# A change to a kernel

A Trainium2 kernel in raw Bass. Each change is traced through the code before it is run; then its result is given, and at the end why.

## The inputs

From the reference program:

~~~python
D_MODEL = 1024
BATCH = 1
SEQ = 128
DEPTH = 1
DEC_BATCH = 1
DEC_SEQ = 1024
PAST_LEN = 256
GRID_W = 64
GLA_HEADS = 4
GLA_DV = (D_MODEL // 2) // GLA_HEADS
GLA_DK = GLA_DV // 2
GLA_GATE_RANK = 16
GLA_GATE_NORM = 16.0
GLA_CHUNK = 64
HEAD_DIM = 64
ATT_HEADS = (D_MODEL // 2) // HEAD_DIM
KV_HEADS = ATT_HEADS // 4
Q_BLOCK = 128
ROPE_THETA = 10000.0
ROPE_AXIS_PAIRS = HEAD_DIM // 4
N_EXPERTS = 32
TOP_K = 4
EXPERT_FF = D_MODEL
SWIGLU_LIMIT = 7.0
SWIGLU_ALPHA = 1.702
RMS_EPS = 1e-6
SPLIT_SIZES = (GLA_HEADS * GLA_DK, GLA_HEADS * GLA_DK, GLA_HEADS * GLA_DV, GLA_HEADS * GLA_DV,
               GLA_GATE_RANK, GLA_GATE_RANK,
               ATT_HEADS * HEAD_DIM, KV_HEADS * HEAD_DIM, KV_HEADS * HEAD_DIM)
D_IN = sum(SPLIT_SIZES)
D_MIX = GLA_HEADS * GLA_DV + ATT_HEADS * HEAD_DIM
kernel_name = "hybrid_gla_gqa_moe_diffusion_step"
~~~

The reference program's inputs, by name, type and shape:

~~~text
x_prompt: float32 [1, 128, 1024]
x_sample: float32 [1, 1024, 1024]
c: float32 [1, 1024]
cache_k: float32 [1, 1, 256, 2, 64]
cache_v: float32 [1, 1, 256, 2, 64]
state_gla_fwd: float32 [1, 1, 4, 64, 128]
state_gla_bwd: float32 [1, 1, 4, 64, 128]
c_ctx: float32 [1024]
w_ada: float32 [1, 1024, 6144]
b_ada: float32 [1, 6144]
norm_mix: float32 [1, 1024]
w_in: float32 [1, 1024, 2336]
w_gate_f: float32 [1, 16, 256]
b_gate_f: float32 [1, 256]
w_gate_b: float32 [1, 16, 256]
b_gate_b: float32 [1, 256]
gla_norm: float32 [1, 128]
q_norm: float32 [1, 64]
k_norm: float32 [1, 64]
w_out: float32 [1, 1024, 1024]
norm_ffn: float32 [1, 1024]
w_router: float32 [1, 1024, 32]
b_router: float32 [1, 32]
w_gu: float32 [1, 32, 1024, 2048]
b_gu: float32 [1, 32, 2048]
w_down: float32 [1, 32, 1024, 1024]
b_down: float32 [1, 32, 1024]
final_norm: float32 [1024]
~~~

## The kernel

This version passes the check below. Parts that the changes do not touch are left out, as marked.

~~~python
import math
import itertools
import concourse.bass as bass
from concourse import mybir
from contextlib import ExitStack, contextmanager
P = 128
class Chain:
    def __init__(self, eng, sem):
        self.eng, self.sem, self.base, self.n = eng, sem, 0, 0
    def start(self, base=0):
        self.base, self.n = base, 0
    def link(self, ins):
# ... lines 13 to 15 left out
def trunk_kernel(nc, t_in, t_out):
    F32, I32, U32 = mybir.dt.float32, mybir.dt.int32, mybir.dt.uint32
    ALU, ACT, AX = mybir.AluOpType, mybir.ActivationFunctionType, mybir.AxisListType
    ds = bass.ds
# ... lines 20 to 23 left out
    TOK = NT * P
    DIN = t_in["w_in"].shape[2]
    HD = t_in["q_norm"].shape[1]
# ... lines 27 to 30 left out
    NE = t_in["w_router"].shape[2]
# ... lines 32 to 34 left out
    H = 512
    KEYS = (NS + NC) * P
    C_LR, C_QB, C_KB = 1536, 1568, 2080
    LISTW = TOK
    PADS = P
    UNIT = 64
# ... lines 41 to 43 left out
    MAX_UNITS = TOK * TOPK // UNIT + NE
    BF = mybir.dt.bfloat16
    hid = lambda name, shape, dt=F32: nc.dram_tensor(name, shape, dt, kind="Internal").ap()
    mod_d = hid("mod_rows", (2, 6, DM))
    x1_d = hid("x_after_mixing", (TOK, DM))
    h2_d = hid("expert_inputs", ((TOK + PADS) * 2, DM), BF)
    moe_d = hid("expert_sums", (TOK + PADS, DM))
    moe_halves = moe_d.rearrange("t (h c) -> (t h) c", h=2)
    list_d = hid("expert_lists", (NE * LISTW, 4), I32)
    bias_d = hid("bias_parts", (NE, 6, 3, H), BF)
# ... lines 54 to 59 left out
    def spread(row, n=P):
        return row.rearrange("(o n) -> o n", o=1).broadcast_to([n, row.shape[0]])
    ctx = ExitStack()
    with ctx:
        W = 53200
        AR = ctx.enter_context(nc.sbuf_tensor("arena", [P, W], F32))
        PS = ctx.enter_context(nc.psum_tensor("psum", [P, 8 * H], F32))
        sems = {}
        def sem(name):
            if name not in sems:
                sems[name] = nc.alloc_semaphore(name=name)
            return sems[name]
        @contextmanager
        def stage(keep):
            with nc.Block() as block:
                yield block
            held_on = "ident_in listed_out listed_in gathered added_up".split()
# ... lines 77 to 84 left out
        def ar(at, n, rows=P, r0=0):
            assert at + n <= W
            return AR[r0:r0 + rows, at:at + n]
        def r3(ap, a):
            return ap.rearrange("p (a b) -> p a b", a=a)
        qkT = r3(ar(0, 4 * TOK), 4)
        v_all = r3(ar(4608, NT * H), NT)
        ga_all = r3(ar(9216, NT * H), NT)
        qaT = r3(ar(13824, 4 * TOK), 4)
        kaT = ar(18432, TOK + NC * P)
        va = r3(ar(19840, (NT + NC) * P), NT + NC)
        lrT = ar(21248, TOK, 2 * RANK)
# ... lines 97 to 115 left out
        def sm(n, rows=P):
            so[0] += n
            assert so[0] <= 52736
            return ar(so[0] - n, n, rows)
        to = [52736]
        def kept(n, rows=P):
            to[0] += n
            return ar(to[0] - n, n, rows)
        ident = kept(P)
        identb = kept(P // 2).bitcast(BF)
        pickrow = kept(4 * UNIT // 2).bitcast(BF)
        RING_A = [r3(ar(4608 + 4096 * i, 4096), KT) for i in range(4)]
        crow = ar(0, P, 2 * KT)
        scT = kept(2 * KT)
# ... lines 130 to 134 left out
        braw = ar(40832, 2048, NE)
        bparts = [ar(at, 1024, NE).bitcast(BF) for at in (42880, 43904, 35200)]
# ... lines 137 to 150 left out
        seen = ar(50048, H).bitcast(I32)
        scP, sel, keep = ar(50688, 32 * KT), ar(50944, 2), ar(50948, H)
        osq = ar(40320, H)
        oattT = r3(ar(36224, 4 * TOK), 4)
        qst = ar(45184, H)
        pr = [ar(45696 + 2 * KEYS * i, 2 * KEYS) for i in range(2)]
        pT = [ar(at, 2 * KEYS) for at in (22400, 6144)]
# ... lines 158 to 170 left out
        w_rt = r3(ar(48128, KT * NE), KT)
        h2s = ar(6144, DM).bitcast(BF)
        spares = r3(ar(51072, TOPK * NE), TOPK)
# ... lines 174 to 176 left out
        w_lo = [[ar(slot(p, c), 1024).bitcast(BF) for c in range(CHUNKS)] for p in range(2)]
        w_hi = [[ar(slot(p, c - 2) + 1024, 1024).bitcast(BF) for c in range(CHUNKS)] for p in range(2)]
        xg, xT = ar(0, H).bitcast(BF), ar(H, H).bitcast(BF)
        gsig, uact = ar(2 * H, H), ar(3 * H, H)
# ... lines 181 to 187 stand in the diff
        ys = [ar(26112 + DM * i, DM) for i in range(NT)]
        yf = [ar(3584 + DM * i, DM) for i in range(4)]
        ssG, msqG, rstdG = (ar(H + 16 * i, NT) for i in range(3))
        LR1 = 2 * RANK + 1
        WG = [ar(at, 2 * P, LR1) for at in (19584, 20992)]
        lrT1 = ar(21248, TOK, LR1)
        negh = kept(10)
        ss, msq, rstd = kept(1), kept(1), kept(1)
# ... lines 196 to 200 left out
        top8i = sm(8).bitcast(U32)
        gsum, gcp, ntop = sm(1), sm(1), sm(1)
        slotf, sloti = sm(4), sm(4).bitcast(I32)
        ent = sm(4 * TOPK).bitcast(I32)
        logit, brt, picked, pickedsum, place, expert, spare = (sm(NE) for _ in range(7))
        tokid = kept(2 * NT + 1)
        padid = tokid[:, 2 * NT:2 * NT + 1]
        cnti, ntl, tstartf = sm(NE).bitcast(I32), sm(NE), sm(NE)
# ... lines 209 to 214 stand in the diff
        def bc(ap, n):
            p_, a_ = ap.shape
            return ap.unsqueeze(2).broadcast_to([p_, a_, n])
        def wait(eng, sem_, value):
            eng.wait_ge(sem_, value)
            if not isinstance(value, int):
                eng.wait_ge(sem("ident_in"), 16)
        def settle(eng, steps):
            eng.sem_inc(sem(steps), 1)
        ADA1 = (2, 3, 0, 1)
        W_PIECES = ((C_LR, 32 + H), (C_KB, 2 * P), (0, H), (512, H), (1024, H))
        with stage("pads_out gate_w_in") as block:
            def tiles(eng, body):
                body(0, 0, 1, False)
                with eng.Fori(0, NS // 2) as i:
# ... lines 230 to 232 left out
            def _(sp):
# ... lines 234 to 244 left out
                def load(g, slot, src_tile):
                    wait(sp, sem("x_transposed"), g - 1)
                    sp.dma_start(xs[slot], x_lat[ds(src_tile * P, P), :]).then_inc(sem(f"x_in{slot}"), 16)
                    wait(sp, sem("rotated"), g - 1)
                    sp.dma_start(rope[slot], t_in["rope"][ds(src_tile * P, P), :]).then_inc(sem(f"rope_in{slot}"), 16)
# ... lines 250 to 257 left out
                with sp.Fori(0, NS // 2 - 1) as i:
# ... lines 259 to 264 left out
            def _(act):
# ... lines 266 to 276 left out
                act.dma_start(nw[:, 0:HD], spread(t_in["q_norm"][0])).then_inc(sem("norms_in"), 16)
                act.dma_start(nw[:, HD:2 * HD], spread(t_in["k_norm"][0])).then_inc(sem("norms_in"), 16)
                act.dma_start(gn, spread(t_in["gla_norm"][0])).then_inc(sem("norms_in"), 16)
# ... lines 280 to 286 stand in the diff
                        act.wait_ge(sem("mod1_summed"), 2 * i + k + 1)
                        nc.scalar.activation(mods[1][:, ADA1[i] * H:(ADA1[i] + 1) * H], bank(6 + k), ACT.Copy).then_inc(sem("shift_kept"), 1)
                act.dma_start(list_d.rearrange("(p a) w -> p (a w)", p=P), t_in["list_pads"].rearrange("(p a) w -> p (a w)", p=P)).then_inc(sem("pads_out"), 16)
                def body(g, b, n, latent):
                    nb, nn = 1 - b, (n if b == 0 else n + 1)
                    wait(act, sem(f"x_in{nb}"), nn * 16)
                    wait(act, sem("x_normed"), g + 1)
                    nc.scalar.activation(xjunk, xs[nb], ACT.Square, accum_out=ss).then_inc(sem("x_squared"), 1)
                    wait(act, sem("proj_qb"), g + 1)
                    wait(act, sem("rotated"), g)
                    nc.scalar.activation(sq[:, 0:H], bank(2), ACT.Square).then_inc(sem("qb_squared"), 1)
                    wait(act, sem("proj_kv"), g + 1)
                    wait(act, sem("lr_transposed"), g)
                    nc.scalar.activation(lrs, bank(3, 32), ACT.Copy).then_inc(sem("lr_staged"), 1)
                    nc.scalar.activation(va[:, ds(g, 1), :], bank(3, P, 32 + P).unsqueeze(1), ACT.Copy).then_inc(sem("va_kept"), 1)
                    nc.scalar.activation(sq[:, H:H + P], bank(3, P, 32), ACT.Square).then_inc(sem("kb_squared"), 1)
                    wait(act, sem("x_transposed"), g + 2)
                    wait(act, sem("proj_ga"), g)
                    nc.scalar.activation(hT[nb], PS[:, 0:DM], ACT.Copy).then_inc(sem("hT_ready"), 1)
                    wait(act, sem("proj_qk"), g + 1)
                    wait(act, sem("qk_transposed"), g)
                    nc.scalar.activation(qks, bank(4), ACT.Copy).then_inc(sem("qk_staged"), 1)
                    wait(act, sem("qk_transposed"), g + 1)
                    nc.scalar.activation(qkT[:, :, ds(g * P, P)], r3(bank(7), 4), ACT.Copy).then_inc(sem("qkT_kept"), 1)
                    wait(act, sem("proj_ga"), g + 1)
                    wait(act, sem("ga_kept"), g)
                    nc.scalar.activation(sg, bank(6), ACT.Sigmoid).then_inc(sem("ga_sig"), 1)
                    wait(act, sem("lr_transposed"), g + 1)
                    nc.scalar.activation(kaT[:, ds(g * P, P)], bank(7, P), ACT.Copy)
                    nc.scalar.activation(lrT[:, ds(g * P, P)], PS[0:32, 7 * H + P:7 * H + 2 * P], ACT.Copy).then_inc(sem("lrT_kept"), 1)
# ... lines 317 to 320 left out
            def _(pool):
# ... lines 322 to 339 left out
                pool.wait_ge(sem("norms_in"), 16 * 8)
                def body(g, b, n, latent):
                    norm_x(g + 2)
                    wait(pool, sem("qk_mean"), g + 1)
                    nc.gpsimd.tensor_tensor(rq, vq, negh, ALU.pow).then_inc(sem("qk_rstd"), 1)
                    wait(pool, sem("qk_scaled"), g + 1)
                    wait(pool, sem("rotated"), g)
                    for lo, m, half in ((0, NH, 0), (H, NKV, 1)):
                        nc.gpsimd.tensor_tensor(r3(qw[:, lo:lo + m * HD], m), r3(qn[:, lo:lo + m * HD], m),
                                                nw[:, half * HD:half * HD + HD].unsqueeze(1).broadcast_to([P, m, HD]),
                                                ALU.mult).then_inc(sem("qk_weighted"), 1)
                    if latent:
                        wait(pool, sem("qk_weighted"), g * 2 + 2)
                        wait(pool, sem(f"rope_in{b}"), (n if b else n - 1) * 16)
                        S2 = rope[b][:, HD:2 * HD]
                        pairs = lambda ap, o: ap.rearrange("p (h c two) -> p h c two", h=NH + NKV, two=2)[:, :, :, o]
                        for o in range(2):
                            nc.gpsimd.tensor_tensor(pairs(qn, o), pairs(qw, 1 - o),
                                                    S2.rearrange("p (c two) -> p c two", two=2)[:, :, o].unsqueeze(1)
                                                    .broadcast_to([P, NH + NKV, HD // 2]),
                                                    ALU.mult).then_inc(sem("swapped"), 1)
                    wait(pool, sem("ga_kept"), g + 1)
                    gg = ga_all[:, ds(g, 1), :].rearrange("p a (h c) -> p (a h) c", h=GH)
                    nc.gpsimd.tensor_tensor(gg, gg, gn.unsqueeze(1).broadcast_to([P, GH, DV]), ALU.mult).then_inc(sem("ga_done"), 1)
                tiles(pool, body)
            @block.vector
            def _(dve):
# ... lines 367 to 378 left out
                def scale_keep(i):
                    for k, mods in enumerate((mAc, mA)):
                        at = slice((ADA1[i] - 2) * H, (ADA1[i] - 1) * H)
                        dve.wait_ge(sem("mod1_summed"), 2 * i + k + 1)
                        nc.vector.scalar_tensor_tensor(mods[0][:, at], bank(6 + k), 1.0, nrow[:, at], ALU.add, ALU.mult).then_inc(sem("scale_kept"), 1)
# ... lines 384 to 401 left out
                def body(g, b, n, latent):
                    own.start(g * 3 if latent else 1)
                    norm_x(g + 1, 1 - b, None, mA)
                    wait(dve, sem("kb_squared"), g + 1)
                    own.link(nc.vector.tensor_reduce(ssq, r3(sq, NH + NKV), AX.X, ALU.add))
                    nc.vector.tensor_scalar(vq, ssq, 1.0 / HD, EPS, ALU.mult, ALU.add).then_inc(sem("qk_mean"), 1)
                    wait(dve, sem("qk_rstd"), g + 1)
                    nc.vector.tensor_tensor(r3(qn[:, 0:H], NH), r3(bank(2), NH), bc(rq[:, 0:NH], HD), ALU.mult).then_inc(sem("q_scaled"), 1)
                    nc.vector.tensor_tensor(r3(qn[:, H:H + P], NKV), r3(bank(3, P, 32), NKV), bc(rq[:, NH:NH + NKV], HD),
                                            ALU.mult).then_inc(sem("qk_scaled"), 1)
                    if latent:
                        C2 = rope[b][:, 0:HD]
                        wait(dve, sem("qk_weighted"), g * 2 + 2)
                        wait(dve, sem(f"rope_in{b}"), (n if b else n - 1) * 16)
                        own.link(nc.vector.tensor_tensor(r3(sq, NH + NKV), r3(qw, NH + NKV),
                                                         C2.unsqueeze(1).broadcast_to([P, NH + NKV, HD]), ALU.mult))
                        wait(dve, sem("swapped"), g * 2)
                        wait(dve, sem("lr_transposed"), g)
                        dve.wait_ge(sem("out_kv"), 32)
                        nc.vector.tensor_tensor(by_head(qr, "r v"), by_head(sq, "v r"), by_head(qn, "v r"), ALU.add)
                        nc.vector.tensor_tensor(qr[:, H:H + P], sq[:, H:H + P], qn[:, H:H + P], ALU.add).then_inc(sem("rotated"), 1)
                    else:
                        dve.wait_ge(sem("qk_weighted"), 2)
                        nc.vector.tensor_copy(by_head(qr, "r v"), by_head(qw, "v r"))
                        nc.vector.tensor_copy(qr[:, H:H + P], qw[:, H:H + P]).then_inc(sem("rotated"), 1)
                    wait(dve, sem("qa_transposed"), g + 1)
                    nc.vector.tensor_copy(qaT[:, :, ds(g * P, P)], r3(bank(7), 4)).then_inc(sem("qaT_kept"), 1)
                    wait(dve, sem("proj_va"), g + 1)
                    nc.vector.tensor_copy(v_all[:, ds(g, 1), :], bank(5).unsqueeze(1)).then_inc(sem("v_kept"), 1)
                    wait(dve, sem("ga_sig"), g + 1)
                    nc.vector.tensor_tensor(ga_all[:, ds(g, 1), :], bank(6).unsqueeze(1), sg.unsqueeze(1), ALU.mult).then_inc(sem("ga_kept"), 1)
# ... lines 433 to 519 left out
        with stage("pads_out cache_in") as block:
            @block.sync
            def _(sp):
# ... lines 523 to 533 left out
                def rows(n):
# ... lines 535 to 568 left out
            def _(act):
# ... lines 570 to 574 left out
                def log(i):
                    act.wait_ge(sem("z_exp"), i + 1)
                    nc.scalar.activation(ag[i], ag[i], ACT.Ln, bias=1.0).then_inc(sem("ln_made"), 1)
# ... lines 578 to 754 left out
            def _(pe):
# ... lines 756 to 796 left out
                def score(s):
# ... lines 798 to 800 left out
                    for u in range(4):
                        for half in range(2):
                            rows = slice(64 * half, 64 * half + 64)
# ... lines 804 to 806 left out
                def mix(s):
# ... lines 808 to 812 left out
                    for q in range(2):
                        out = lambda half: bank(o_bank(s) + half, P, q * P)
                        if s:
                            for u in (q, 2 + q):
                                for half in range(2):
                                    rows = slice(64 * half, 64 * half + 64)
# ... lines 819 to 846 left out
        SCALE = float(HD) ** -0.5
        RG = NH // NKV
# ... lines 849 to 866 left out
        with stage("pads_out mE_in w_out_in") as block:
            @block.sync
            def _(sp):
# ... lines 870 to 875 left out
                for v in range(NKV):
                    rows = t_in["w_out"][0, H + v * RG * HD:H + (v + 1) * RG * HD, :].rearrange("(r d) n -> d r n", d=HD)
                    sp.dma_start(w_out[heads_rows(v), KT // 2:KT, :], rows).then_inc(sem("w_out_in"), 16)
                for k, (x0, x1) in enumerate(((0, 4), (4, 6))):
# ... lines 880 to 882 left out
                    for i in range(3):
                        sp.wait_ge(sem("bias_part"), 3 * k + i + 1)
                        sp.dma_start(bias_d[:, x0:x1, i, :], bparts[i][:, 0:(x1 - x0) * H].rearrange("e (x c) -> e x c", x=x1 - x0)).then_inc(sem(f"bias_out{i}"), 16)
# ... lines 886 to 889 left out
                sp.dma_start(h2_d[2 * TOK:2 * (TOK + PADS), :].rearrange("(p h) c -> p (h c)", h=2).rearrange("p (a c) -> p a c", a=KT),
                             zeros.bitcast(BF).unsqueeze(1).broadcast_to([P, KT, 2 * P])).then_inc(sem("zeros_out"), 16)
# ... lines 892 to 895 left out
            def _(pool):
                def q_slices(g, n):
                    for r in range(RG):
                        if n is not None:
                            wait(pool, sem("scored"), n * 3 + r * 3 + 3)
                        nc.gpsimd.tensor_copy(qst[:, r * P:(r + 1) * P], qaT[:, r, ds(g * P, P)]).then_inc(sem("q_staged"), 1)
# ... lines 902 to 920 left out
            def _(act):
                def exps(n, r, between=None):
                    for v in range(NKV):
                        at = v * RG + r
# ... lines 925 to 927 left out
                        nc.scalar.activation(pr[r % 2][:, v * KEYS:(v + 1) * KEYS], PS[:, v * KEYS:(v + 1) * KEYS], ACT.Exp,
                                             bias=nmx[:, at:at + 1], scale=SCALE, accum_out=rs[:, at:at + 1]).then_inc(sem("exp_made"), 1)
                act.wait_ge(sem("kcT_made"), 1)
                nc.scalar.activation(kaT[:, TOK:TOK + NC * P], bank(O_BANK, NC * P), ACT.Copy).then_inc(sem("kcT_kept"), 1)
# ... lines 932 to 955 left out
            def _(dve):
# ... lines 957 to 975 left out
                def close(g, mixed):
                    wait(dve, sem("mixed"), mixed)
                    wait(dve, sem("share_kept"), g + 1)
                    nc.vector.tensor_tensor(oattT[:, :, ds(g * P, P)], r3(bank(O_BANK), RG), r3(share, RG), ALU.mult).then_inc(sem("norm_done"), 1)
# ... lines 980 to 1008 left out
            def _(pe):
# ... lines 1010 to 1029 left out
                def spread_shares(shares):
                    for r in range(RG):
                        for v in range(NKV):
                            at = v * RG + r
# ... lines 1034 to 1117 left out
        with stage(" ".join(arrived(0, c) for c in range(EARLY))) as block:
            @block.sync
            def _(sp):
                def tile(g, x_src):
# ... lines 1122 to 1128 left out
                    sp.dma_start(x1_d[ds(g * P, P), :], x1).then_inc(sem("x1_out"), 16)
                    wait(sp, sem("h2_split"), g + 1)
                    sp.dma_start(h2_d[ds(g * (2 * P), 2 * P), :].rearrange("(p h) c -> p (h c)", h=2), h2s).then_inc(sem("h2_out"), 16)
# ... lines 1132 to 1137 left out
            def _(act):
# ... lines 1139 to 1155 left out
                def gates_exp(b):
                    wait(act, sem("top_made"), b + 1)
                    nc.scalar.activation(exg, top8[:, 0:TOPK], ACT.Exp, bias=ntop, accum_out=gsum).then_inc(sem("gates_exp"), 1)
# ... lines 1159 to 1162 left out
                def body(g, b=None):
                    b = g % 2 if b is None else b
                    turned_h2(g - 1)
                    if not isinstance(g, int) or g < LATE:
                        turned_mix(g + 1, 1 - b)
                    square(g)
                    gates_exp(g - 1)
                    h2_hi(g)
# ... lines 1171 to 1174 left out
            def _(pool):
                pool.wait_ge(sem("pads_out"), 16)
                def stage_mix(g, b):
                    wait(pool, sem("mix_transposed"), g)
                    nc.gpsimd.tensor_copy(mixs, ga_all[:, ds(g, 1), :].rearrange("p o c -> p (o c)")).then_inc(sem("mix_staged"), 1)
                    if not isinstance(g, int) or g >= 2:
                        wait(pool, sem("projected"), g - 1)
                    nc.gpsimd.tensor_copy(r3(mixT[b][:, H:2 * H], 4), oattT[:, :, ds(g * P, P)]).then_inc(sem("attT_made"), 1)
# ... lines 1183 to 1185 left out
                def scatter(b):
                    wait(pool, sem("entries_made"), b + 1)
                    settle(pool, "pool_steps")
                    for k in range(TOPK):
                        pool.indirect_dma_start(out=list_d, out_offset=bass.IndirectOffsetOnAxis(ap=sloti[:, k:k + 1].bitcast(U32), axis=0),
                                                in_=ent[:, 4 * k:4 * k + 4], in_offset=None).then_inc(sem("listed_out"), 16)
# ... lines 1192 to 1194 left out
                def body(g, b=None):
                    b = g % 2 if b is None else b
                    if not isinstance(g, int) or g < LATE:
                        stage_mix(g + 1, 1 - b)
                    if not isinstance(g, int) or g >= 2:
                        scatter(g - 2)
                    norm(g)
# ... lines 1202 to 1206 left out
            def _(dve):
# ... lines 1208 to 1263 left out
                def body(g, b=None):
                    entered = not isinstance(g, int) or g >= 2
                    own.start(NORM_LINKS + (g - 1) * (NORM_LINKS + PICK_LINKS) + ((g - 2) * ENTER_LINKS if entered else 0))
                    if entered:
                        enter(g - 2)
                    front(g)
                    pick(g - 1)
                    norm(g)
                    assert own.n == NORM_LINKS + PICK_LINKS + ENTER_LINKS * entered, own.n
# ... lines 1273 to 1282 left out
                own.link(nc.vector.tensor_tensor_scan(tstartf, ones[:, 0:NE], ntl, 0.0, ALU.mult, ALU.add))
                nc.vector.tensor_copy(tstart[:, 1:NE + 1], tstartf).then_inc(sem("tiles_known"), 1)
                nc.vector.tensor_scalar(tlast, tstartf, -1.0, None, ALU.add).then_inc(sem("tiles_known"), 1)
            @block.tensor
            def _(pe):
# ... lines 1288 to 1311 left out
                def route(b):
                    wait(pe, sem("h2T_made"), b + 1)
                    wait(pe, sem("top_made"), b)
                    for j in range(KT):
                        last = nc.tensor.matmul(bank(6, NE), h2T[:, j * P:(j + 1) * P], w_rt[:, j, :], start=(j == 0), stop=(j == KT - 1))
                    last.then_inc(sem("routed"), 1)
                def rank(b):
                    wait(pe, sem("picked_made"), b + 1)
                    wait(pe, sem("entries_made"), b)
                    nc.tensor.matmul(bank(7, NE), upper, picked, start=True, stop=False)
                    nc.tensor.matmul(bank(7, NE), ones, pickedsum, start=False, stop=True).then_inc(sem("placed"), 1)
# ... lines 1323 to 1327 left out
                def body(g, b=None):
                    b = g % 2 if b is None else b
                    project(g, 0, b)
                    if not isinstance(g, int) or g >= 2:
                        rank(g - 2)
                    turn_h2(g - 1)
                    if not isinstance(g, int) or g < LATE:
                        turn_mix(g + 1)
                    project(g, 1, b)
                    route(g - 1)
# ... lines 1338 to 1343 left out
                nc.tensor.matmul(bank(6, NE), ones, pickedsum, start=True, stop=True).then_inc(sem("counted"), 1)
        def bound(eng, e):
            return eng.value_load(tstart[0:1, ds(e, 1)], min_val=0, max_val=MAX_UNITS)
        def last_unit(eng, e):
            return eng.value_load(tlast[0:1, ds(e, 1)], min_val=0, max_val=MAX_UNITS)
        def experts(eng, expert):
            expert(0, 0)
            with eng.Fori(0, (NE - 2) // 2) as i:
                expert(i * 2 + 1, 1)
                expert(i * 2 + 2, 0)
            expert(NE - 1, 1)
        def final(e):
            return isinstance(e, int) and e == NE - 1
        def expert_units(eng, body):
            def expert(e, p):
                s = 0 if isinstance(e, int) and e == 0 else bound(eng, e)
                n = bound(eng, e + 1)
                body(e, p, s, True)
                with eng.If_lt(eng.to_reg(s + 1), n):
                    with eng.Fori(s + 1, n) as j:
                        body(e, p, j, False)
            experts(eng, expert)
        def expert_units_dividing(eng, body):
            def between(e, p, s1, last):
                with eng.If_lt(eng.to_reg(s1), last):
                    with eng.Fori(s1, last) as j:
                        body(e, p, j, False, None)
            def expert(e, p):
                s = 0 if isinstance(e, int) and e == 0 else bound(eng, e)
                if final(e):
                    body(e, p, s, True, None)
                    between(e, p, s + 1, bound(eng, NE))
                    return
                last = last_unit(eng, e)
                with eng.If_lt(eng.to_reg(s), last):
# ... lines 1379 to 1381 left out
                with eng.If_lt(eng.to_reg(last), s + 1):
                    body(e, p, s, True, s + 1)
            experts(eng, expert)
        def chunks_to_divide(e, p, first, last):
            if first:
                yield e, p, 10
                yield e, p, 11
                if not final(e):
# ... lines 1390 to 1394 left out
        opening = lambda j: isinstance(j, int)
        group = lambda g: slice(64 * g, 64 * g + 64)
        B_GATE, B_UP, B_Y, B_ACT, B_X = range(5)
        SWISH_TOP = 7.0 / (1.0 + math.exp(-1.702 * 7.0))
        with stage("") as block:
            @block.sync
            def _(sp):
# ... lines 1402 to 1407 left out
                for c in range(CHUNKS - 2, CHUNKS):
                    wait(sp, sem(f"used{c - 10}"), bound(sp, 1))
                    load(1, 1, c)
                def reload(e, p):
                    past, present = bound(sp, e - 1), bound(sp, e)
# ... lines 1413 to 1415 left out
                    for c in range(CHUNKS - 2, CHUNKS):
                        wait(sp, sem(f"used{c - 10}"), present)
                        load(e, p, c)
                with sp.Fori(0, (NE - 2) // 2) as i:
                    reload(i * 2 + 2, 0)
                    reload(i * 2 + 3, 1)
                wait(sp, sem("used11"), bound(sp, NE - 1))
# ... lines 1423 to 1437 left out
            def _(pool):
                nc.gpsimd.memset(yo, 0.0).then_inc(sem("y_made"), DELAY)
                nc.gpsimd.memset(held, 0.0).then_inc(sem("held_cleared"), 1)
                pool.wait_ge(sem("held_cleared"), 1)
                slots = held.bitcast(I32).rearrange("p (u w) -> p u w", w=2)[:, :, 0]
                nc.gpsimd.tensor_copy(slots, padid.broadcast_to([P, DELAY + 1])).then_inc(sem("held_made"), 1)
                pool.sem_inc(sem("x_turned"), 1)
                pool.wait_ge(sem("held_made"), 1)
                def gather(j):
# ... lines 1447 to 1453 stand in the diff
                    nc.gpsimd.tensor_copy(moved, held[:, 0:2 * DELAY]).then_inc(sem("moved_made"), 1)
# ... lines 1455 to 1461 stand in the diff
                def add_up(j):
                    wait(pool, sem("taken"), j * 2 + 2)
                    wait(pool, sem("y_made"), j + 1)
                    settle(pool, "pool_steps")
# ... lines 1466 to 1487 stand in the diff
                for i in range(DELAY):
                    shift(T + i, False)
                    add_up(T + i)
                wait(pool, sem("added_up"), T * 16 + 16 * DELAY)
                wait(pool, sem("gathered"), T * 16 + 16)
                pool.sem_inc(sem("all_added"), 1)
                for g in range(NT):
                    pool.wait_ge(sem("final_mean"), g + 1)
# ... lines 1496 to 1505 stand in the diff
                    elif not opening(e) or e > 0:
                        wait(act, sem(f"lo_made{c + 10}"), e)
                    wait(act, sem(arrived(p, c)), (e - p) * 8 + 16)
                    nc.scalar.activation(w_hi[p][c], raw[p][c], ACT.Copy).then_inc(sem(f"hi_made{c}"), 1)
                def keep_x(j):
                    wait(act, sem("x_turned"), j + 2)
                    if not opening(j):
                        wait(act, sem("used7"), j)
                    nc.scalar.activation(xT, bank(B_X).bitcast(BF), ACT.Copy).then_inc(sem("xT_made"), 1)
# ... lines 1515 to 1517 left out
                def sigmoid(j):
                    wait(act, sem("used3"), j + 1)
                    if not opening(j):
                        wait(act, sem("act_turned"), j)
                    nc.scalar.activation(uact, bank(B_GATE), ACT.Sigmoid, scale=1.702).then_inc(sem("sig_made"), 1)
                def result(j):
# ... lines 1524 to 1532 stand in the diff
                for c in range(4, 10):
                    hi(0, 0, c)
                def body(e, p, j, first, n):
                    last = n is not None
                    chunks = chunks_to_divide(e, p, first, last)
                    def divide(count):
# ... lines 1539 to 1548 stand in the diff
                        act.wait_ge(sem("used7"), 1)
# ... lines 1550 to 1562 stand in the diff
                act_hi(T - 1)
                result(T - 1)
                for g in range(NT):
                    act.wait_ge(sem("final_summed"), g + 1)
                    nc.scalar.activation(x1s[g], ys[g], ACT.Square, accum_out=ssG[:, g:g + 1]).then_inc(sem("final_squared"), 1)
            @block.vector
# ... lines 1569 to 1576 stand in the diff
                def act_lo(j):
                    wait(dve, sem("ahi_made"), j + 1)
                    nc.vector.tensor_tensor(aT_lo, bank(B_ACT), aT_hi, ALU.subtract).then_inc(sem("alo_made"), 1)
                def swish(j):
                    wait(dve, sem("sig_made"), j + 1)
                    nc.vector.tensor_tensor(gsig, bank(B_GATE), uact, ALU.mult).then_inc(sem("g_made"), 1)
                def up(j):
# ... lines 1584 to 1586 left out
                    own.link(nc.vector.tensor_scalar(uact, bank(B_UP), 8.0, -6.0, ALU.min, ALU.max))
# ... lines 1588 to 1591 left out
                def body(e, p, j, first, n):
                    last = n is not None
                    chunks = chunks_to_divide(e, p, first, last)
                    def divide(count):
                        for at in itertools.islice(chunks, count):
                            lo(*at)
                    if last:
                        divide(1)
                    if not opening(j):
                        act_lo(j - 1)
                    if last:
                        divide(1)
                    swish(j)
                    divide(1)
                    up(j)
                    divide(None)
                expert_units_dividing(dve, body)
                T = dve.value_load(tstart[0:1, NE:NE + 1], min_val=0, max_val=MAX_UNITS)
# ... lines 1610 to 1631 left out
            def _(pe):
                def turn_x(j):
                    wait(pe, sem("gathered"), j * 16 + 16)
                    to = bank(B_X).bitcast(BF)
                    for q in range(8):
                        last = nc.tensor.transpose(to[:, q * P:(q + 1) * P], xg[:, q * P:(q + 1) * P], identb)
                    last.then_inc(sem("x_turned"), 1)
                def turn_act(j):
                    wait(pe, sem("act_made"), j + 1)
# ... lines 1641 to 1649 stand in the diff
                    for kk in range(2):
                        k = c % 4 * 2 + kk
                        cols = slice((k % 4) * P + (k // 4) * 64, (k % 4) * P + (k // 4) * 64 + 64)
                        for part, w in ((0, wh), (0, wl), (1, wh)):
                            for g in range(2):
                                last = nc.tensor.matmul(bank(b)[group(g)], parts[part][:, cols], w[:, kk, g * H:(g + 1) * H],
                                                        start=False, stop=(k == KT - 1 and part == 1))
                    last.then_inc(sem(f"used{c}"), 1)
                x_parts = (xT[:, 0:H], xT[:, H:2 * H])
                a_parts = (aT_hi, aT_lo)
# ... lines 1660 to 1675 stand in the diff
                    if not opening(j):
                        turn_act(j - 1)
# ... lines 1678 to 1684 stand in the diff
                        down(j - 1, 1 - p if first else p, e if first else e + 1)
                expert_units(pe, body)
                T = pe.value_load(tstart[0:1, NE:NE + 1], min_val=0, max_val=MAX_UNITS)
                turn_act(T - 1)
                down(T - 1, 1, NE)
def constants(NS, NT, NE, LISTW, HD, grid_w=64, theta=10000.0):
    import numpy as np
    out = {"ident": np.eye(P, dtype=np.float32)}
    col, row = np.arange(P)[None, :], np.arange(P)[:, None]
    out["upper"] = (col > row).astype(np.float32)
    see = np.stack([np.stack([row <= col] * 2, 1), np.stack([row >= col] * 2, 1)], 1)
    out["seen"] = see.astype(np.int32).reshape(P, 4 * P)
    out["keep"] = (np.arange(NT * P) % P != 0).astype(np.float32)
    token = row + P * np.arange(NT)[None, :]
    halves = np.stack([2 * token, 2 * token + 1], 2).reshape(P, 2 * NT)
# ... lines 1700 to 1706 stand in the diff
    pads[:, 2] = pads[:, 0] + 1
    out["list_pads"] = pads
    t = np.arange(NS * P)
    inv = (1.0 / (theta ** (np.arange(HD // 4, dtype=np.float32) / np.float32(HD // 4)))).astype(np.float32)
    ang = np.concatenate([(t // grid_w)[:, None].astype(np.float32) * inv, (t % grid_w)[:, None].astype(np.float32) * inv], 1)
    cos, sin = np.cos(ang).astype(np.float32), np.sin(ang).astype(np.float32)
    out["rope"] = np.concatenate([np.repeat(cos, 2, 1), np.stack([-sin, sin], 2).reshape(NS * P, HD)], 1).astype(np.float32)
    return {k: np.ascontiguousarray(v) for k, v in out.items()}
# ... lines 1715 to 1719 left out
def kernel(**inputs):
    import numpy as np
# ... lines 1722 to 1724 left out
    arrays = {n: np.ascontiguousarray(inputs[n]) for n in _INS}
    arrays.update(constants(8, 9, 32, 1152, 64))
    t_in, t_out, given = {}, {}, {}
    for n, a in arrays.items():
        given[f"in_{n}"] = a
        t_in[n] = nc.dram_tensor(f"in_{n}", a.shape, mybir.dt.from_np(a.dtype), kind="ExternalInput").ap()
# ... lines 1731 to 1735 left out
~~~

## The check

Each version is built for the chip and then run in the instruction-level simulator with its race detector on. The run must end, and the outputs must be finite and agree with the reference within bounds. A version can fail by a data race, a semaphore race, a deadlock, NaN or inf, wrong values, a read of memory that it has not written, or a refusal by the build. The simulator fills memory that was never written with NaN and refuses most reads of bytes that still belong to an earlier tile.

## Change 1, to the kernel above

~~~diff
--- before.py
+++ after.py
@@ -181,7 +181,8 @@
         aT = ar(4 * H, H).bitcast(BF)
         aT_hi, aT_lo = aT[:, 0:H], aT[:, H:2 * H]
         yo = ar(5 * H, H)
-        rows_gu, rows_dn = ar(6 * H, H // 2).bitcast(BF), ar(6 * H + H // 2, H // 2).bitcast(BF)
+        rows = ar(6 * H, H // 2).bitcast(BF)
+        pickmore = ar(6 * H + H // 2, H // 2).bitcast(BF)
         x1s = [ar(13824 + DM * i, DM) for i in range(NT)]
         mG = [ar(23040 + DM * c, DM) for c in range(2)]
         fn = ar(25088, DM)
@@ -209,6 +210,7 @@
         tstart = kept(NE + 1).bitcast(I32)
         tlast = kept(NE).bitcast(I32)
         listed, held, moved = kept(2).bitcast(I32), kept(2 * DELAY + 2), kept(2 * DELAY)
+        present = kept(2).bitcast(I32)
         assert to[0] <= W
         def bank(b, n=H, off=0):
             return PS[:, b * H + off:b * H + off + n]
@@ -280,7 +282,7 @@
                 act.dma_start(upper, t_in["upper"]).then_inc(sem("norms_in"), 16)
                 act.dma_start(tokid, t_in["tokid"]).then_inc(sem("norms_in"), 16)
                 act.dma_start(expert, spread(t_in["expert_id"])).then_inc(sem("norms_in"), 16)
-                act.dma_start(pickrow.bitcast(I32), t_in["bias_rows"]).then_inc(sem("norms_in"), 16)
+                act.dma_start(pickrow.bitcast(I32), t_in["bias_rows"][:, 0:4 * UNIT // 2]).then_inc(sem("norms_in"), 16)
                 act.dma_start(brt, spread(t_in["b_router"][0])).then_inc(sem("norms_in"), 16)
                 for i in range(2, 4):
                     for k, mods in enumerate((mAc, mA)):
@@ -1447,7 +1449,7 @@
                     wait(pool, sem("x_turned"), j + 1)
                     settle(pool, "pool_steps")
                     pool.indirect_dma_start(out=xg, out_offset=None, in_=h2_d,
-                                            in_offset=bass.IndirectOffsetOnAxis(ap=listed.bitcast(U32)[:, 0:1], axis=0)).then_inc(sem("gathered"), 16)
+                                            in_offset=bass.IndirectOffsetOnAxis(ap=present.bitcast(U32)[:, 0:1], axis=0)).then_inc(sem("gathered"), 16)
                 def shift(j, fresh):
                     wait(pool, sem("added_up"), j * 16)
                     settle(pool, "pool_steps")
@@ -1455,7 +1457,7 @@
                     wait(pool, sem("moved_made"), j + 1)
                     settle(pool, "pool_steps")
                     if fresh:
-                        nc.gpsimd.tensor_copy(held[:, 0:2], listed.bitcast(F32)).then_inc(sem("taken"), 1)
+                        nc.gpsimd.tensor_copy(held[:, 0:2], present.bitcast(F32)).then_inc(sem("taken"), 1)
                     else:
                         pool.sem_inc(sem("taken"), 1)
                     nc.gpsimd.tensor_copy(held[:, 2:2 * DELAY + 2], moved).then_inc(sem("taken"), 1)
@@ -1466,22 +1468,35 @@
                     pool.indirect_dma_start(out=moe_halves,
                                             out_offset=bass.IndirectOffsetOnAxis(ap=held.bitcast(U32)[:, 2 * DELAY:2 * DELAY + 1], axis=0),
                                             in_=yo, in_offset=None, compute_op=ALU.add).then_inc(sem("added_up"), 16)
-                def body(e, j, s):
-                    wait(pool, sem("gathered"), j * 16)
-                    wait(pool, sem("taken"), j * 2)
-                    row = nc.s_assert_within(e * LISTW + (j - s) * UNIT, 0, (NE - 1) * LISTW + TOK - UNIT,
+                def fetch(e, at):
+                    row = nc.s_assert_within(e * LISTW + at * UNIT, 0, (NE - 1) * LISTW + TOK - UNIT,
                                              skip_runtime_bounds_check_because="an expert has at most TOK rows, in TOK / 64 units")
                     pairs = list_d[ds(row, UNIT), :].rearrange("t (h w) -> t h w", h=2)
                     for h in range(2):
                         pool.dma_start(listed[group(h), :], pairs[:, h, :]).then_inc(sem("listed_in"), 16)
+                def body(j, following):
                     wait(pool, sem("listed_in"), j * 32 + 32)
+                    if not opening(j):
+                        wait(pool, sem("gathered"), j * 16)
+                        wait(pool, sem("taken"), j * 2)
+                    settle(pool, "pool_steps")
+                    nc.gpsimd.tensor_copy(present, listed).then_inc(sem("present_kept"), 1)
+                    wait(pool, sem("present_kept"), j + 1)
                     gather(j)
+                    if following is not None:
+                        fetch(*following)
                     shift(j, True)
                     add_up(j)
-                with pool.Fori(0, NE) as e:
-                    s, n = bound(pool, e), bound(pool, e + 1)
-                    with pool.Fori(s, n) as j:
-                        body(e, j, s)
+                def units(e):
+                    s, last = bound(pool, e), last_unit(pool, e)
+                    with pool.If_lt(pool.to_reg(s), last):
+                        with pool.Fori(s, last) as j:
+                            body(j, (e, j + 1 - s))
+                    body(last, None if final(e) else (e + 1, 0))
+                fetch(0, 0)
+                with pool.Fori(0, NE - 1) as e:
+                    units(e)
+                units(NE - 1)
                 T = pool.value_load(tstart[0:1, NE:NE + 1], min_val=0, max_val=MAX_UNITS)
                 wait(pool, sem("gathered"), T * 16)
                 gather(T)
@@ -1496,10 +1511,12 @@
                     nc.gpsimd.tensor_tensor(rstdG[:, g:g + 1], msqG[:, g:g + 1], negh[:, 0:1], ALU.pow).then_inc(sem("final_rstd"), 1)
             @block.scalar
             def _(act):
-                def bias_gu(e):
-                    act.dma_start(rows_gu[0:12, :], bias_d[ds(e, 1), 0:4].rearrange("o x r c -> (o x r) c")).then_inc(sem("b_gu_in"), 16)
-                def bias_dn(e):
-                    act.dma_start(rows_dn[0:6, :], bias_d[ds(e, 1), 4:6].rearrange("o x r c -> (o x r) c")).then_inc(sem("b_dn_in"), 16)
+                def bias_gu(e, p):
+                    act.dma_start(rows[12 * p:12 * p + 12, :], bias_d[ds(e, 1), 0:4].rearrange("o x r c -> (o x r) c")).then_inc(sem("b_gu_in"), 16)
+                def bias_dn(e, p):
+                    if not opening(e) or e > 0:
+                        wait(act, sem("b_dn_in"), e * 16)
+                    act.dma_start(rows[24 + 6 * p:30 + 6 * p, :], bias_d[ds(e, 1), 4:6].rearrange("o x r c -> (o x r) c")).then_inc(sem("b_dn_in"), 16)
                 def hi(e, p, c):
                     if c >= 2:
                         wait(act, sem(f"lo_made{c - 2}"), e + 1)
@@ -1524,9 +1541,10 @@
                     wait(act, sem("used11"), j + 1)
                     wait(act, sem("taken"), j * 2 + 2 * (DELAY + 1))
                     nc.scalar.activation(yo, bank(B_Y), ACT.Copy, scale=held[:, 2 * DELAY + 1:2 * DELAY + 2]).then_inc(sem("y_made"), 1)
-                act.wait_ge(sem("rows_cleared"), 2)
-                bias_gu(0)
-                bias_dn(0)
+                act.wait_ge(sem("rows_cleared"), 1)
+                bias_gu(0, 0)
+                bias_dn(0, 0)
+                act.dma_start(pickmore.bitcast(I32), t_in["bias_rows"][:, 4 * UNIT // 2:12 * UNIT // 2]).then_inc(sem("picks_in"), 16)
                 for c in range(4):
                     hi(0, 0, c)
                 keep_x(0)
@@ -1539,10 +1557,12 @@
                         for at in itertools.islice(chunks, count):
                             hi(*at)
                     if last:
-                        divide(2)
+                        divide(2 if first else 1)
                     if not opening(j):
                         act_hi(j - 1)
                     sigmoid(j)
+                    if first and not final(e):
+                        bias_gu(e + 1, 1 - p)
                     divide(2)
                     if opening(j):
                         act.wait_ge(sem("x_turned"), 3)
@@ -1550,13 +1570,11 @@
                         nc.scalar.activation(xT, bank(B_X).bitcast(BF), ACT.Copy).then_inc(sem("xT_made"), 1)
                     else:
                         keep_x(j + 1)
-                    if last:
-                        bias_gu(e + 1)
                     divide(2 if first else 1)
                     if not opening(j):
                         result(j - 1)
-                        if first:
-                            bias_dn(e)
+                    if first and not final(e):
+                        bias_dn(e + 1, 1 - p)
                     divide(None)
                 expert_units_dividing(act, body)
                 T = act.value_load(tstart[0:1, NE:NE + 1], min_val=0, max_val=MAX_UNITS)
@@ -1569,8 +1587,7 @@
             def _(dve):
                 own = Chain(dve, sem("own_f"))
                 LINKS = 1
-                nc.vector.memset(rows_gu, 0.0).then_inc(sem("rows_cleared"), 1)
-                nc.vector.memset(rows_dn, 0.0).then_inc(sem("rows_cleared"), 1)
+                nc.vector.memset(rows, 0.0).then_inc(sem("rows_cleared"), 1)
                 def lo(e, p, c):
                     wait(dve, sem(f"hi_made{c}"), e + 1)
                     nc.vector.tensor_tensor(w_lo[p][c], raw[p][c], w_hi[p][c], ALU.subtract).then_inc(sem(f"lo_made{c}"), 1)
@@ -1641,9 +1658,11 @@
                     for k in range(4):
                         last = nc.tensor.transpose(bank(B_ACT, P, k * P), uact[:, k * P:(k + 1) * P], ident)
                     last.then_inc(sem("act_turned"), 1)
-                def bias(b, rows, first):
-                    for g in range(2):
-                        nc.tensor.matmul(bank(b)[group(g)], pickrow[:, (first + g) * UNIT:(first + g + 1) * UNIT], rows, start=True, stop=False)
+                def bias(b, first):
+                    for n in range(2):
+                        at = first + n
+                        of = pickrow[:, at * UNIT:(at + 1) * UNIT] if at < 4 else pickmore[:, (at - 4) * UNIT:(at - 3) * UNIT]
+                        nc.tensor.matmul(bank(b)[group(n)], of, rows, start=True, stop=False)
                 def product(b, parts, p, c, e1):
                     wait(pe, sem(f"lo_made{c}"), e1)
                     wh, wl = r3(w_hi[p][c], 2), r3(w_lo[p][c], 2)
@@ -1660,16 +1679,17 @@
                 def down(j, p, e1):
                     wait(pe, sem("b_dn_in"), e1 * 16)
                     wait(pe, sem("y_made"), j + DELAY)
-                    bias(B_Y, rows_dn, 0)
+                    bias(B_Y, 8 + 2 * p)
                     wait(pe, sem("alo_made"), j + 1)
                     for c in range(8, 12):
                         product(B_Y, a_parts, p, c, e1)
                 turn_x(0)
+                pe.wait_ge(sem("picks_in"), 16)
                 def body(e, p, j, first):
                     wait(pe, sem("b_gu_in"), e * 16 + 16)
                     if not opening(j):
                         wait(pe, sem("g_made"), j)
-                    bias(B_GATE, rows_gu, 0)
+                    bias(B_GATE, 4 * p)
                     wait(pe, sem("xT_made"), j + 1)
                     for c in range(4):
                         product(B_GATE, x_parts, p, c, e + 1)
@@ -1678,7 +1698,7 @@
                     turn_x(j + 1)
                     if not opening(j):
                         wait(pe, sem("act_made"), j)
-                    bias(B_UP, rows_gu, 2)
+                    bias(B_UP, 4 * p + 2)
                     for c in range(4, 8):
                         product(B_UP, x_parts, p, c, e + 1)
                     if not opening(j):
@@ -1700,7 +1720,7 @@
     out["cond_sum"] = (row % 32 == np.arange(2)[None, :]).astype(np.float32)
     out["tokid"] = np.concatenate([halves, 2 * NT * P + row], 1).astype(np.float32)
     out["expert_id"] = np.arange(NE, dtype=np.float32)
-    rows = np.repeat((row // 3 == np.arange(4)[None, :]), 32, 1)
+    rows = np.repeat((row // 3 == np.arange(12)[None, :]), 32, 1)
     out["bias_rows"] = np.where(rows, 0x3F803F80, 0).astype(np.int32)
     pads = np.zeros((NE * LISTW, 4), np.int32)
     pads[:, 0] = 2 * (NT * P + np.arange(NE * LISTW) % 64)
~~~

### Trace

1. The hunks, in order.
 - `rows_gu` and `rows_dn` become one `rows` (columns 3072 to 3327, as bf16 [128, 512]) and `pickmore` (3328 to 3583).
 - `present = kept(2)` is added.
 - The `pickrow` load now takes columns 0:128 of `bias_rows`.
 - `gather` and `shift` read `present` instead of `listed`.
 - The Pool body is split into `fetch`, `body` and `units`, with a new semaphore `present_kept`.
 - `bias_gu` and `bias_dn` take a parity, and write partitions 12p.. and 24+6p.. of `rows`.
 - ScalarE's start waits for `rows_cleared` 1 and loads `pickmore` with `picks_in`.
 - `bias_gu(e + 1, 1 - p)` moves to after `sigmoid(j)`, and `bias_dn(e + 1, 1 - p)` stands after `result(j - 1)`. The `divide` counts change.
 - VectorE clears `rows` once.
 - PE's `bias` picks a block by number and uses `rows` as its moving operand.
 - The host table grows to 12 blocks.

2. Space. The visible `kept` calls are 128 + 64 + 128 + 16 + 10 + 3 + 19 + 33 + 32 + 2 + 2, plus `held` and `moved`. The limit is 464 columns (53200 − 52736). DELAY and some lines are left out, so the total cannot be formed. Growth is 2 columns (8 bytes), and the assert cannot be decided from the print. `pickmore` ends at 7H = 3584, where `yf` begins, so it overlaps nothing new.

3. Table shapes. `np.repeat(..., 32, 1)` over 12 blocks gives [128, 384] int32. `pickrow` takes 0:128, which is 256 bf16, or blocks 0 to 3. `pickmore` takes 128:384, which is 512 bf16, or blocks 4 to 11. Block k selects partitions 3k to 3k+2. Gate at p=1 uses blocks 4 and 5, partitions 12 to 17; up uses 6 and 7, partitions 18 to 23. Down at p=0 uses 8 and 9, partitions 24 to 29; at p=1 it uses 10 and 11, partitions 30 to 35. These match the DMA destinations. The `norms_in` count stays at eight. `pickmore` is written by ScalarE's DMA before PE's `pe.wait_ge(sem("picks_in"), 16)`, so its first read is covered.

4. Pool lists, first trip. `fetch(0, 0)` brings `listed_in` to 32. `body` at j=0 waits for 32, then copies to `present` and waits for `present_kept` ≥ 1. Then it gathers and fetches for unit 1. Can that fetch overwrite `listed` while the copy still reads it? `wait(pool, sem("present_kept"), j + 1)` stands before it, so no. At j=5 the wait is for 192, and exactly six pairs have been issued, so no later DMA can fill the count.

5. Can the copy at j overwrite `present` under gather j−1 or the copy to `held`? The waits for `gathered` at j*16 and `taken` at j*2 precede it. At j=1 these are 16 and 2, which is all of unit 0's increments. The last body has `following` None, and `gather(T)` rereads `present`, which still holds the last unit's rows. Largest row: e=31, at ≤ 17, giving 31*1152 + 1088, inside the asserted bound. `fetch(0, 0)` passes a plain integer to `s_assert_within`; its handling of that is not printed.

6. The copy `nc.gpsimd.tensor_copy(present, listed)` is int32 to int32 and carries gate weights as bit patterns. If it went through fp32, a pattern near 0x3E800000 would lose about six low bits, a relative change of some 4e-6. Row numbers are below 2^24 and stay exact. No large value error follows.

7. Empty experts: `body(last, ...)` always runs. `expert_units` likewise runs its first body unconditionally, so both agree on one unit at least per expert. `units(NE - 1)` keeps one body per unit too.

8. The bias loads on PE. The new matmul is `nc.tensor.matmul(bank(b)[group(n)], of, rows, start=True, stop=False)`. `of` has all 128 partitions and so does `rows`. Every bias matmul thus reads every partition of `rows`, the other expert's parts included, even though their weights are zero. The question is which DMA can write any part of `rows` during such a read.

9. Start of the stage. ScalarE issues `bias_gu(0, 0)` (partitions 0 to 11, `b_gu_in`) and `bias_dn(0, 0)` (partitions 24 to 29, `b_dn_in`). For e=0 `bias_dn` waits for nothing. PE's first body waits for `picks_in` 16 and for `b_gu_in` at 0*16 + 16, then runs `bias(B_GATE, 0)`, reading partitions 24 to 29. Its only wait on `b_dn_in` is in `down`, which runs at the next unit. Does issue order help, since `picks_in` is for a DMA issued after `bias_dn`? The Trainium skill, in its DMA page, says completion is not FIFO per issuing engine and that only the full count shows that all data landed. The write to 24 to 29 and the read of `rows` are unordered. Formerly `rows_dn` was another buffer, read only after `b_dn_in`.

10. A middle place. In expert 0's first body, ScalarE runs `sigmoid(0)`, which waits for `used3` ≥ 1, then issues `bias_gu(1, 1)` into partitions 12 to 23. PE, after signalling `used3`, turns x and runs `bias(B_UP, 2)`, which reads all of `rows`. PE has no wait for `b_gu_in` 32 there, and ScalarE has none for `used7`. This write and read are unordered as well. The removed placement came after `keep_x(j + 1)`, which waits for `used7` at j+1 and so covered the reads.

11. `bias_dn(e + 1, 1 - p)` in a later first unit is issued after `result(j - 1)`. Its waits cover `used11` for j−1, but PE may already be in unit j+1's `bias(B_GATE, ...)`, which reads partitions 24 to 35. For e=1 the same overlap repeats with the other parity. The last expert issues no further loads.

12. Values under these overlaps: zero weights multiply finite old or new bf16 data, and `rows_cleared` 1 is waited for before the first DMA, so NaN is not implied. The selected partitions are loaded before use: gate and up by `b_gu_in`, down by `b_dn_in`.

13. The `divide` change on ScalarE, `2 if first else 1`, alters how many `hi` steps precede `act_hi`. `divide(None)` still exhausts the generator. Its exact list is partly left out, so no cycle can be shown or excluded in full.

14. Weighing. The Pool rework closes through `present_kept`, `gathered` and `taken`. The merged `rows` buffer does not close: the first bias matmul reads partitions that `bias_dn(0, 0)` may still be writing, and `bias(B_UP, 2)` reads beside `bias_gu(1, 1)`. Both are missing orderings on any input. The `kept` total and the integer passed to `s_assert_within` remain small build risks. The forecast is a data race in SBUF on `rows` between a ScalarE-issued DMA and PE.

Verdict before the run: it fails with a data race (chance of passing: 6 in 100).

### Result

The version failed with a data race.

~~~text
RaceCondition: Single-core race (core 0)
WRITE(arena) without proper synchronization with prior op READ(arena) which is PE instruction #3050, but this WRITE is only synchronized with PE instructions through #3040. The current op is SDMA packets on HWDGE queue of Activation (qActDynamicHW) engines 0,1,2,3,4,5,6,7,8,9,10,11 (#17 on engine 0).
Prior Instruction I-7470 :  PE Matmult out=[dt.float32@psum_set+262656:[[4096, 64], [1, 512]]] in=[dt.bfloat16@arena_set+6144:[[106400, 128], [1, 512]], dt.bfloat16@arena_set+106048:[[106400, 128], [1, 64]]] start_tensor_calc=True stop_tensor_calc=False tile_size=(128, 64) tile_position=(0, 64) 
Current Instruction I-5734 : ACT DMACopy out=[dt.bfloat16@arena_set+1282944:[[106400, 12], [1, 512]]] in=[dt.bfloat16@bias_parts_set+9216:[[512, 12], [1, 512]]] queue=qActDynamicHW mode=Copy oob_is_err=True cce_op=AluOpType.bypass single_packet=False ant_dge_precooked=True  update:S[b_gu_in]+=16
~~~

## Trying a fix

Step 10 found it: the write is `bias_gu(1, 1)` into partitions 12 to 23; PE #3050 is group 1 of `bias(B_UP, 2)`; #3040 fits `used3`. Steps 9 and 11 are the same slip. Both loads need `used8`, with PE held until they land.

~~~diff
--- before.py
+++ after.py
@@ -1562,6 +1562,4 @@
                         act_hi(j - 1)
                     sigmoid(j)
-                    if first and not final(e):
-                        bias_gu(e + 1, 1 - p)
                     divide(2)
                     if opening(j):
@@ -1571,9 +1569,12 @@
                     else:
                         keep_x(j + 1)
+                    if first and not final(e):
+                        if not opening(j):
+                            wait(act, sem("used8"), j)
+                        bias_gu(e + 1, 1 - p)
+                        bias_dn(e + 1, 1 - p)
                     divide(2 if first else 1)
                     if not opening(j):
                         result(j - 1)
-                    if first and not final(e):
-                        bias_dn(e + 1, 1 - p)
                     divide(None)
                 expert_units_dividing(act, body)
@@ -1687,5 +1688,7 @@
                 pe.wait_ge(sem("picks_in"), 16)
                 def body(e, p, j, first):
-                    wait(pe, sem("b_gu_in"), e * 16 + 16)
+                    loaded = e * 16 + (16 if first or final(e) else 32)
+                    wait(pe, sem("b_gu_in"), loaded)
+                    wait(pe, sem("b_dn_in"), loaded)
                     if not opening(j):
                         wait(pe, sem("g_made"), j)
~~~

`used8` at j follows the last bias read of PE's body j; the opening unit already waits for `used7`. PE then waits for both full loads before its next bias read, so writes and reads of `rows` alternate. Reaching `used8` needs only earlier ScalarE and VectorE work, so no cycle shows in the printed lines. The left-out chunk lines and the Pool rework, perhaps not yet fully exercised, are the remaining risks; passing is likelier than not. Chance of passing: 77 in 100.

The patched version passed the check.

The run confirms that `rows` is now free of races in the simulator (not run on a chip). The patch cures the fault: each load comes after a bias read and lands before the next. It gives up overlap, since PE's next unit waits for the next expert's loads. The forecast's "needs only earlier ScalarE and VectorE work" is false: `turn_x(j + 1)` also waits for Pool's `gathered`. No other printed place needs mending.

## Why change 1 failed

The deciding rule, from the message and the code, is that a matmul reads all its operand's partitions, those with zero weight included. A load into any part of `rows` therefore has to be ordered against every bias matmul, not only against those that select the part.

Before the change `rows_gu` and `rows_dn` were separate. The `rows_gu` load followed a wait for `used7` at j+1, and `rows_dn` was read only after `b_dn_in`.

On a chip, block 3 selects partitions 9 to 11 only, so the racing rows meet zero weights and finite data. By the code the sum is likely unharmed (not run).

The trace in hindsight. The forecast was right. Step 10 decided it, with `used3` as ScalarE's last cover. Step 9 is false about its pair, `bias_dn(0, 0)` against the first gate bias. The later load of `pickmore`, on the same queue, has 128 partitions and so runs on all sixteen DMA engines; `bias_dn(0, 0)` has six rows and uses six of them. By the Trainium skill's DMA page, an engine's completion increment lands only after that engine's earlier writes, so the full count of `picks_in`, for which PE waits, covers `bias_dn(0, 0)`. The message does not name this pair. Step 14 repeats the error, and the text of the fix is wrong to call step 9 the same slip. Step 11's overlap is a real one, and the patched version orders it by `used8` and the added wait for `b_dn_in`. The doubts about the `kept` total and the plain integer given to `s_assert_within` are settled for the build, because the version ran. Step 13 rested on left-out lines of the chunk generator; the patched version ran to its end with the new counts.

To carry over. When operands of separate buffers are merged into one and selected by zero weights, check every DMA into any partition of it against every matmul that reads the whole buffer. A load moved earlier must be ordered after the last such read before it, and the next such read after the load.
